# A change to a kernel

A Trainium2 kernel in Tile. Each change is traced through the code before it is run; then its result is given, and at the end why.

## The inputs

From the reference program:

~~~python
D_MODEL = 1024
BATCH = 1
SEQ = 128
DEPTH = 2
DEC_BATCH = 1
DEC_SEQ = 256
PAST_LEN = 128
GRID_W = 64
CONV_DIM = 512
CONV_K = 3
NA_HEADS = 8
NA_HD = 64
NA_WIN_R = 8
NA_WIN_C = 16
MLA_HEADS = 8
MLA_NOPE = 64
MLA_ROPE = 32
MLA_V = 64
Q_LORA = 256
KV_LORA = 128
FFN_DIM = 2816
N_BRANCH = 3
N_MOD = 9
ROPE_BASE = 10000.0
EPS = 1e-6
Q_BLOCK = 128
NEG_INF = -1e30
MLA_SCALE = (MLA_NOPE + MLA_ROPE) ** -0.5
NA_SCALE = NA_HD ** -0.5
IN_SPLITS = (CONV_DIM, CONV_DIM, CONV_DIM,
             NA_HEADS * NA_HD, NA_HEADS * NA_HD, NA_HEADS * NA_HD,
             Q_LORA, KV_LORA, MLA_ROPE,
             D_MODEL, D_MODEL, D_MODEL)
IN_DIM = 3 * CONV_DIM + 3 * NA_HEADS * NA_HD + Q_LORA + KV_LORA + MLA_ROPE + N_BRANCH * D_MODEL
kernel_name = "hybrid_diffusion_conv_na_mla_step"
~~~

The reference program's inputs, by name, type and shape:

~~~text
x_prompt: float32 [1, 128, 1024]
x_sample: float32 [1, 256, 1024]
cache_na_k: float32 [1, 2, 8, 128, 64]
cache_na_v: float32 [1, 2, 8, 128, 64]
cache_mla_ckv: float32 [1, 2, 128, 128]
cache_mla_krope: float32 [1, 2, 128, 32]
c: float32 [1, 1024]
c_ctx: float32 [1024]
w_ada: float32 [2, 1024, 9216]
b_ada: float32 [2, 9216]
norm_g: float32 [2, 3, 1024]
w_ffn1_gate: float32 [2, 1024, 2816]
w_ffn1_up: float32 [2, 1024, 2816]
w_ffn1_down: float32 [2, 2816, 1024]
w_ffn2_gate: float32 [2, 1024, 2816]
w_ffn2_up: float32 [2, 1024, 2816]
w_ffn2_down: float32 [2, 2816, 1024]
w_in: float32 [2, 1024, 6560]
conv_w: float32 [2, 3, 512]
conv_b: float32 [2, 512]
na_rpb: float32 [2, 8, 15, 31]
mla_qnorm: float32 [2, 256]
w_uq: float32 [2, 256, 768]
mla_kvnorm: float32 [2, 128]
w_ukv: float32 [2, 128, 1024]
w_conv_out: float32 [2, 512, 1024]
w_na_out: float32 [2, 512, 1024]
w_mla_out: float32 [2, 512, 1024]
w_o: float32 [2, 1024, 1024]
final_g: float32 [1024]
~~~

## The kernel

This version passes the check below.

~~~python
from contextlib import ExitStack
import numpy as np
import concourse.bass as bass
import concourse.tile as tile
from concourse import mybir
from concourse._compat import with_exitstack
F32 = mybir.dt.float32
F32R = mybir.dt.float32r
BF16 = mybir.dt.bfloat16
I32 = mybir.dt.int32
AF = mybir.ActivationFunctionType
ALU = mybir.AluOpType
AX = mybir.AxisListType
PSUM = bass.MemoryType.PSUM
P = 128
L = 2
D = 1024
KD = 8
F = 2816
KF = 22
NCTX = 128
NLAT = 256
TOK = NCTX + NLAT
PAST = 128
ALLK = TOK + PAST
GRID_W = 64
WIN_R, WIN_C = 8, 16
NMOD = 9
EPS = 1e-6
NA_SCALE = 0.125
MLA_SCALE = float(96 ** -0.5)
STREAMS = ((0, slice(0, NCTX)), (1, slice(NCTX, TOK)))
BPC = 8
RAW = 3
RAWA = 2
AHEAD = 3
SBUFS = AHEAD + 1
GROUP = 6
STEPS = {2: (0, 1, 0, 2, 1, 0), 3: (3, 2, 1, 4, 3, 2), 4: (5, 4, 3, 6, 5, 4), 5: (7, 6, 5, 7), 6: (6,), 7: (7,)}
START_STEPS = {4: (0, 1, 0, 2, 1, 0), 5: (3, 2, 1, 4, 3, 2), 6: (5, 4, 3, 6, 5, 4), 7: (7, 6, 5, 7, 6, 7)}
START = {0: 0, 1: 1, 3: 2, 5: 3}
O_B, O_C, O_X = 0, 512, 1024
O_Q, O_K, O_V = 1536, 2048, 2560
O_CQ, O_CKV, O_KR = 3072, 3328, 3456
O_G = 3488
SWAP = [8 + i if i < 8 else i - 8 for i in range(16)] + [24 + i if i < 8 else 8 + i for i in range(16)]
def plan():
    items = [("ahead", 1)]
    def blk(name, l, k, cols):
        items.append(("d", name, l, k * P, cols))
    def tile_of(name, l, kt, c0):
        for k in range(kt):
            blk(name, l, k, slice(c0, c0 + P))
    def place(name=None):
        items.append(("place", name))
    def ffn(l, n):
        g, u, dn = (f"w_ffn{1 + n // 2}_{x}" for x in ("gate", "up", "down"))
        start = (l, n) == (0, 0)
        for k in range(KD):
            if start and k in START:
                items.extend(("s", 0, m, START[k], i) for m in (1, 0) for i in range(2))
            for f in range(GROUP // 2):
                blk(g, l, k, slice(f * P, f * P + P))
                blk(u, l, k, slice(f * P, f * P + P))
        if start:
            items.append(("ahead", AHEAD))
        for f in range(GROUP // 2, KF):
            for k in range(KD):
                for name in (g, u):
                    blk(name, l, k, slice(f * P, f * P + P))
                if f > GROUP // 2 and k % 4 == 3:
                    place((l, n, "up"))
        for m in range(KD):
            for half in range(2):
                for k in range(half * KF // 2, (half + 1) * KF // 2):
                    blk(dn, l, k, slice(m * P, m * P + P))
                if m < KD - 1:
                    place()
    def mixers(l):
        kr = [O_KR + i for i in range(32)] + [O_KR + i for i in SWAP]
        for k in range(KD):
            for cols in (slice(O_CQ, O_CQ + P), slice(O_CQ + P, O_CKV), slice(O_CKV, O_KR), kr + kr,
                         slice(O_Q, O_Q + P), slice(O_Q + P, O_Q + 2 * P)):
                blk("w_in", l, k, cols)
        for base in (O_Q, O_K):
            for j in range(2 if base == O_Q else 0, 4):
                tile_of("w_in", l, KD, base + j * P)
        for j in range(4):
            blk("w_ukv", l, 0, [2 * j * 128 + 64 + x for x in range(64)]
                + [(2 * j + 1) * 128 + 64 + x for x in range(64)])
        conv = iter([(j, o) for j in range(4) for o in (O_C, O_X, O_B)])
        def query(h):
            q = [h * 96 + 64 + x for x in range(32)] + [h * 96 + 64 + x for x in SWAP]
            nope = [h * 96 + x for x in range(64)]
            for k in range(2):
                blk("w_uq", l, k, nope + q if h % 2 else q + nope)
            if h % 2 == 0:
                blk("w_ukv", l, 0, [(h + 1) * 128 + x for x in range(64)] + [h * 128 + x for x in range(64)])
        query(0)
        query(1)
        for i in (*range(8), *range(8, 18, 2)):
            if i + 2 < 8:
                query(i + 2)
            if i == 8:
                for k in range(KD):
                    for j in range(4):
                        blk("w_in", l, k, slice(O_V + j * P, O_V + j * P + P))
            for _ in range(FILL[i]):
                j, o = next(conv)
                tile_of("w_in", l, KD, o + j * P)
        for m in range(KD):
            for b in range(3):
                tile_of("w_in", l, KD, O_G + b * D + m * P)
                place()
            for name in ("w_conv_out", "w_na_out", "w_mla_out"):
                tile_of(name, l, 4, m * P)
            place()
        for m in range(KD):
            tile_of("w_o", l, KD, m * P)
    for l in range(L):
        ffn(l, 0)
        mixers(l)
        ffn(l, 2)
    return items
FILL = {0: 1, 1: 1, 2: 1, 3: 0, 4: 1, 5: 0, 6: 1, 7: 0, 8: 0, 10: 2, 12: 2, 14: 2, 16: 1}
def modulations():
    at = [x[1] for x in plan() if x[0] == "place"]
    up = max(i for i, x in enumerate(at) if x == (0, 0, "up"))
    first = [(0, 2), (0, 4), (0, 3)]
    rest = [(0, m) for m in (5, 7, 6, 8)] + [(1, m) for m in (1, 0, 2, 4, 3, 5, 7, 6, 8)]
    out = {}
    for vectors, lo, hi in ((first, 2, up), (rest, up + 1, int(len(at) * SPREAD))):
        tiles = [("a", *v, t) for v in vectors for t in range(KD)]
        for i, x in enumerate(tiles):
            out.setdefault(lo + i * (hi - lo) // len(tiles), []).append(x)
    return out
SPREAD = 0.8
ADA = modulations()
def chunks():
    items = plan()
    dense = [x for x in items if x[0] == "d"]
    dense += [dense[-1]] * (-len(dense) % BPC)
    order, n, done, ahead, places = [], 0, 0, 0, 0
    for x in items:
        if x[0] == "ahead":
            ahead = x[1]
        elif x[0] == "s":
            order.append(x)
        elif x[0] == "place":
            order.extend(ADA.get(places, []))
            places += 1
        else:
            while done * BPC < min((n // BPC + ahead + 1) * BPC, len(dense)):
                order.append(("d", dense[done * BPC:(done + 1) * BPC]))
                done += 1
            n += 1
    return order
def pack(inputs):
    order = chunks()
    out = np.empty((len(order), P, BPC * P), np.float32)
    for i, c in enumerate(order):
        if c[0] == "a":
            at = c[2] * D + c[3] * P
            out[i] = inputs["w_ada"][c[1], :, at:at + P].T
        elif c[0] == "s":
            at = c[2] * D + c[3] * 2 * P
            w = inputs["w_ada"][c[1], c[4] * D // 2:(c[4] + 1) * D // 2, at:at + 2 * P]
            out[i].reshape(P, 4, 2 * P)[:] = w.reshape(4, P, 2 * P).transpose(1, 0, 2)
        else:
            for b, (_, name, l, r, cols) in enumerate(c[1]):
                out[i, :, b * P:(b + 1) * P] = inputs[name][l][r:r + P, cols]
    return out
C_ID, C_ONE, C_CSE, C_CSO, C_CSK, C_PM, C_MASK, C_END = 0, 128, 256, 640, 1024, 1408, 1536, 1600
def constants():
    cst = np.zeros((P, C_END), np.float32)
    cst[:, C_ID:C_ID + P] = np.eye(P)
    cst[:, C_ONE:C_ONE + P] = 1.0
    inv = (1.0 / (np.float32(10000.0) ** (np.arange(8, dtype=np.float32) / np.float32(8)))).astype(np.float32)
    t = np.arange(NLAT)
    cos, sin = np.empty((32, NLAT), np.float32), np.empty((32, NLAT), np.float32)
    for half, pos in enumerate((t // GRID_W, t % GRID_W)):
        ang = pos.astype(np.float32)[None, :] * inv[:, None]
        for part, sign in ((0, -1.0), (1, 1.0)):
            r = half * 16 + part * 8
            cos[r:r + 8] = np.cos(ang)
            sin[r:r + 8] = sign * np.sin(ang)
    rope = np.zeros((64, TOK), np.float32)
    rope[:32, :NCTX] = 1.0
    rope[:32, NCTX:] = cos
    rope[32:, NCTX:] = sin
    cst[:, C_CSE:C_CSO] = np.concatenate([rope, np.ones((64, TOK), np.float32)])
    cst[:, C_CSO:C_CSK] = np.concatenate([np.ones((64, TOK), np.float32), rope])
    cst[:64, C_CSK:C_PM] = rope
    cst[:64, C_PM:C_MASK] = (np.arange(64)[:, None] % 32 == np.arange(P)[None, :] % 32)
    col = np.arange(GRID_W)
    start = np.clip(col - WIN_C // 2, 0, GRID_W - WIN_C)
    rel = col[None, :] - start[:, None]
    mask = np.where((rel >= 0) & (rel < WIN_C), 0.0, -1e30).astype(np.float32)
    cst[:, C_MASK:] = np.concatenate([mask, mask])
    return cst
V_C, V_BADA, V_NG, V_FG, V_CW, V_CB, V_QN, V_KN, V_END = 0, 16, 160, 208, 216, 240, 248, 252, 254
def vectors(x):
    def cols(a):
        return np.asarray(a).reshape(-1, P).T
    v = np.empty((P, V_END), np.float32)
    v[:, V_C:V_BADA:2] = cols(x["c_ctx"])
    v[:, V_C + 1:V_BADA:2] = cols(x["c"])
    v[:, V_BADA:V_NG] = cols(x["b_ada"])
    v[:, V_NG:V_FG] = cols(x["norm_g"])
    v[:, V_FG:V_CW] = cols(x["final_g"])
    v[:, V_CW:V_CB] = cols(x["conv_w"])
    v[:, V_CB:V_QN] = cols(x["conv_b"])
    v[:, V_QN:V_KN] = cols(x["mla_qnorm"])
    v[:, V_KN:] = cols(x["mla_kvnorm"])
    return v
class Ring:
    def __init__(self, order, size):
        self.order, self.size = order, size
        self.at = self.used = 0
class Weights:
    def __init__(self, nc, pool, src):
        self.nc, self.pool, self.src = nc, pool, src
        self.order = chunks()
        self.tiles = {}
        self.rings = {"raw": Ring([i for i, c in enumerate(self.order) if c[0] != "a"], RAW),
                      "rawa": Ring([i for i, c in enumerate(self.order) if c[0] == "a"], RAWA)}
        self.dense = [i for i, c in enumerate(self.order) if c[0] == "d"]
        self.adas = iter([i for i, c in enumerate(self.order) if c[0] in "as"])
        self.parts = {}
        self.split_at = 0
        self.n = 0
        self.ahead = 1
    def pump(self, tag, upto=None):
        ring = self.rings[tag]
        while ring.at < (upto or len(ring.order)):
            i = ring.order[ring.at]
            if self.order[i][0] == "s":
                self.tiles[i] = self.start.pop(0)
            elif ring.used < ring.size:
                self.tiles[i] = self.pool.tile([P, BPC * P], F32, tag=tag, bufs=ring.size, name=tag)
                ring.used += 1
            else:
                break
            self.nc.sync.dma_start(out=self.tiles[i], in_=self.src[i])
            ring.at += 1
    def release(self, i):
        tag = "rawa" if self.order[i][0] == "a" else "raw"
        del self.tiles[i]
        self.rings[tag].used -= 1
        self.pump(tag)
    def split(self, upto):
        nc = self.nc
        while self.split_at <= min(upto, len(self.dense) - 1):
            i = self.dense[self.split_at]
            raw = self.tiles[i]
            hi = self.pool.tile([P, BPC * P], F32R, tag="hi", bufs=SBUFS, name="hi")
            lo = self.pool.tile([P, BPC * P], F32R, tag="lo", bufs=SBUFS, name="lo")
            nc.scalar.copy(hi, raw)
            nc.vector.tensor_tensor(lo, raw, hi.bitcast(F32), op=ALU.subtract)
            self.parts[self.split_at] = (hi, lo)
            self.release(i)
            self.split_at += 1
    def prepare(self):
        self.split(self.n // BPC + self.ahead)
    def next(self, n=1):
        u, b = divmod(self.n, BPC)
        if b == 0:
            self.split(u + self.ahead)
            self.parts.pop(u - 1, None)
        assert b + n <= BPC
        self.n += n
        return tuple(x[:, b * P:(b + n) * P] for x in self.parts[u])
    def ada(self):
        i = next(self.adas)
        return i, self.order[i], self.tiles[i]
@with_exitstack
def step_kernel(ctx, tc, xT, cc, wst, cst_d, vec_d, rpb, ck_na, cv_na, ck_kv, ck_r, yd, o_k, o_v, o_ckv, o_kr):
    nc = tc.nc
    ctx.enter_context(tc.manual_schedule())
    base = ctx.enter_context(tc.tile_pool(name="base", bufs=1))
    psum = ctx.enter_context(tc.tile_pool(name="psum", bufs=8, space=PSUM))
    def ps():
        return psum.tile([P, 512], F32, tag="ps", name="ps")
    def wt(n=TOK):
        return base.tile([P, TOK], F32, tag="w", bufs=8, name="w")[:, :n]
    def small(n, dtype=F32):
        return base.tile([P, 16], dtype, tag="small", bufs=16, name="small")[:, :n]
    def mm3(out, w, x, start, stop):
        nc.tensor.matmul(out, w[0], x[0], start=start, stop=False)
        nc.tensor.matmul(out, w[0], x[1], start=False, stop=False)
        nc.tensor.matmul(out, w[1], x[0], start=False, stop=stop)
    def split(hi, lo, full):
        nc.scalar.copy(hi, full)
        nc.vector.tensor_tensor(lo, full, hi.bitcast(F32), op=ALU.subtract)
    cb = base.tile([P, 2, D], F32, name="cb")
    X = base.tile([P, KD, TOK], F32, name="X")
    vec = base.tile([P, V_END], F32, name="vec")
    cst = base.tile([P, C_END], F32, name="cst")
    nc.sync.dma_start(out=vec, in_=vec_d)
    nc.sync.dma_start(out=cst[:, :C_CSE], in_=cst_d[:, :C_CSE])
    ident = cst[:, C_ID:C_ID + P]
    ones = cst[:, C_ONE:C_ONE + P]
    W = Weights(nc, base, wst)
    up = base.tile([P, TOK + 4], F32, name="up")
    nc.gpsimd.memset(up, 0.0)
    mods = [base.tile([P, NMOD, KD, 2], F32, name=f"mod{l}") for l in range(L)]
    hh = base.tile([P, KD, TOK + 2], F32R, name="hh")
    hl = base.tile([P, KD, TOK + 2], F32R, name="hl")
    def add_bias(l, m, t, n):
        b = vec[:, V_BADA + (l * NMOD + m) * KD + t:][:, :n]
        mod = mods[l][:, m, t:t + n, :]
        nc.vector.tensor_tensor(mod, mod, b.unsqueeze(2).to_broadcast([P, n, 2]), op=ALU.add)
    def start_quarter(m, c, cz):
        acc = ps()
        for half in range(2):
            i, what, raw = W.ada()
            assert what == ("s", 0, m, c, half), (what, m, c, half)
            w = raw.rearrange("p (k n) -> p k n", k=4)
            for j in range(4):
                nc.tensor.matmul(acc[32 * j:32 * j + 32, 0:2 * P], cz[:, 4 * half + j, :], w[:, j, :],
                                 start=half == 0, stop=half == 1)
        t = wt(2 * P)
        nc.vector.tensor_copy(t, acc[:, 0:2 * P])
        def finish():
            tp = ps()
            for i in range(2):
                nc.tensor.transpose(tp[:, i * P:(i + 1) * P], t[:, i * P:(i + 1) * P], ident)
            nc.vector.tensor_reduce(mods[0][:, m, 2 * c:2 * c + 2, :],
                                    tp[:, 0:2 * P].rearrange("p (i j v) -> p i v j", i=2, j=4)[:, :, 0:2, :],
                                    axis=AX.X, op=ALU.add)
            add_bias(0, m, 2 * c, 2)
        return finish
    place = iter(range(10000))
    def ada():
        for _, l, m, t in ADA.get(next(place), []):
            i, what, w = W.ada()
            assert what == ("a", l, m, t), (what, l, m, t)
            for v in range(2):
                junk = base.tile([P, D], BF16, tag="junk", name="junk")
                nc.vector.scalar_tensor_tensor(junk, w, 1.0, cb[:, v], op0=ALU.mult, op1=ALU.mult,
                                               accum_out=mods[l][:, m, t, v:v + 1])
            W.release(i)
            if t == KD - 1:
                add_bias(l, m, 0, KD)
    def newton(v, y, a):
        nc.vector.tensor_scalar(a.bitcast(I32), v.bitcast(I32), 1, None, op0=ALU.logical_shift_right)
        nc.vector.tensor_scalar(y.bitcast(I32), a.bitcast(I32), -1, 0x5F3759DF, op0=ALU.mult, op1=ALU.add)
        for _ in range(3):
            nc.vector.tensor_tensor(a, y, y, op=ALU.mult)
            nc.vector.scalar_tensor_tensor(a, a, -0.5, v, op0=ALU.mult, op1=ALU.mult)
            nc.vector.scalar_tensor_tensor(y, a, 1.5, y, op0=ALU.add, op1=ALU.mult)
    def rsqrt(v, n):
        y = small(n)
        newton(v, y, small(n))
        return y
    def inverse_rms():
        ss = ps()
        for n, sq in enumerate(sums):
            nc.tensor.matmul(ss[:, :TOK], ones_r, sq, start=n == 0, stop=n == 1)
        v, a = wt(), wt()
        rb = base.tile([P, TOK], F32, tag="rb", name="rb")
        nc.vector.tensor_scalar(v, ss[:, :TOK], 1.0 / D, EPS, op0=ALU.mult, op1=ALU.add)
        newton(v, rb, a)
        return rb
    def rms_sums(parts):
        ss = ps()
        for j, (squares, _) in enumerate(parts):
            for i in range(3):
                for n, sq in enumerate(squares):
                    nc.tensor.matmul(ss[:, 3 * j + i:3 * j + i + 1], sq[:, i * P:(i + 1) * P], ones[:, 0:1],
                                     start=n == 0, stop=n == len(squares) - 1)
        n = 3 * len(parts)
        v = small(n)
        for j, (_, count) in enumerate(parts):
            nc.vector.tensor_scalar(v[:, 3 * j:3 * j + 3], ss[:, 3 * j:3 * j + 3], 1.0 / count, EPS,
                                    op0=ALU.mult, op1=ALU.add)
        y = rsqrt(v, n)
        return [y[:, 3 * j:3 * j + 3] for j in range(len(parts))]
    def everywhere(y):
        rb = ps()
        for i in range(3):
            nc.tensor.matmul(rb[:, i * P:(i + 1) * P], y[:, i:i + 1].to_broadcast([P, P]), ident, start=True, stop=True)
        return rb[:, :TOK]
    sumsq, sums = [], []
    ones_r = base.tile([P, P], F32R, name="ones_r")
    nc.scalar.copy(ones_r, ones)
    def split_squares():
        sums[:] = [base.tile([P, TOK], F32R, tag=x, name=x) for x in ("sqh", "sql")]
        split(sums[0], sums[1], sumsq[0])
    def add_square(t, last=False):
        if t == 0:
            sumsq[:] = [base.tile([P, TOK], F32, tag="acc", bufs=1, name="acc")]
            nc.scalar.activation(sumsq[0], X[:, 0, :], AF.Square)
        else:
            q = wt()
            nc.scalar.activation(q, X[:, t, :], AF.Square)
            if last:
                sumsq.append(q)
            else:
                nc.vector.tensor_tensor(sumsq[0], sumsq[0], q, op=ALU.add)
    A = {}
    def scales(l, idx, ts=slice(0, KD)):
        if ts.start == 0:
            A[0] = base.tile([P, KD, 2], F32, tag="A", bufs=2, name="A")
        m, g = mods[l], vec[:, V_NG + (l * 3 + idx) * KD:][:, ts]
        nc.vector.scalar_tensor_tensor(
            A[0][:, ts], m[:, 3 * idx + 1, ts], 1.0, g.unsqueeze(2).to_broadcast([P, ts.stop - ts.start, 2]),
            op0=ALU.add, op1=ALU.mult)
        b = m[:, 3 * idx, ts]
        nc.vector.tensor_copy(hh[:, ts, TOK:], b)
        nc.vector.tensor_tensor(hl[:, ts, TOK:], b, hh[:, ts, TOK:].bitcast(F32), op=ALU.subtract)
    def scaled(t):
        for s, sl in STREAMS:
            nc.scalar.activation(hh[:, t, sl], X[:, t, sl], AF.Copy, scale=A[0][:, t, s:s + 1])
        for s, sl in STREAMS:
            nc.vector.scalar_tensor_tensor(hl[:, t, sl], X[:, t, sl], A[0][:, t, s:s + 1],
                                           hh[:, t, sl].bitcast(F32), op0=ALU.mult, op1=ALU.subtract)
    def norm_tile(l, idx, t, rb):
        h = wt()
        nc.vector.tensor_tensor(h, X[:, t, :], rb, op=ALU.mult)
        yield
        for s, sl in STREAMS:
            nc.scalar.activation(h[:, sl], h[:, sl], AF.Identity, bias=mods[l][:, 3 * idx, t, s:s + 1],
                                 scale=A[0][:, t, s:s + 1])
        yield
        split(hh[:, t, :TOK], hl[:, t, :TOK], h)
        yield
    def first_group(l, idx, pool=None):
        steps = START_STEPS if pool else STEPS
        at_rms = 3 if pool else 1
        if pool:
            cz = pool.tile([P, KD, 32], F32, name="cz")
            nc.vector.memset(cz, 0.0)
            nc.scalar.activation(cz[:, :, 0:2], vec[:, V_C:V_BADA].rearrange("p (k v) -> p k v", v=2), AF.Silu)
        rest = {}
        def start(c):
            for finish in rest.pop(c):
                finish()
            scales(0, 0, slice(2 * c, 2 * c + 2))
            if c == 0:
                W.split(0)
            for t in (2 * c, 2 * c + 1):
                scaled(t)
            if c < 2:
                add_square(2 * c)
                add_square(2 * c + 1)
        out = [ps() for _ in range(GROUP)]
        for k in range(KD):
            if pool and k in START:
                rest[START[k]] = [start_quarter(m, START[k], cz) for m in (1, 0)]
                if k == 0:
                    start(0)
            for j, o in enumerate(out):
                if pool and k % 2 and k < KD - 1 and j == 2:
                    W.prepare()
                    start(k // 2 + 1)
                mm3(o[:, :TOK + 2], W.next(), (hh[:, k, :], hl[:, k, :]), k == 0, k == KD - 1)
            if pool and k == 2:
                for t in range(4, KD):
                    add_square(t)
                split_squares()
            if k == at_rms:
                rb = inverse_rms()
                tiles = [norm_tile(l, idx, t, rb) for t in range(KD)]
            for t in steps.get(k, ()):
                next(tiles[t])
        b = small(2 * GROUP)
        for j, o in enumerate(out):
            nc.vector.tensor_copy(b[:, 2 * j:2 * j + 2], o[:, TOK:TOK + 2])
        return out, rb, b
    def kt(h, k):
        return h[0][:, k, :TOK], h[1][:, k, :TOK]
    def dense_tile(h, n=KD, halfway=None):
        out = ps()
        for k in range(n):
            if halfway and k == n // 2:
                halfway()
            mm3(out[:, :TOK], W.next(), kt(h, k), k == 0, k == n - 1)
        return out
    def update(l, idx, half, following):
        g = base.tile([P, KD, 2], F32, tag="G", bufs=2, name="G")
        nc.vector.tensor_scalar(g, mods[l][:, 3 * idx + 2], half, None, op0=ALU.mult)
        def one(t, out):
            for s, sl in STREAMS:
                nc.vector.scalar_tensor_tensor(X[:, t, sl], out[:, sl], g[:, t, s:s + 1], X[:, t, sl],
                                               op0=ALU.mult, op1=ALU.add)
            W.prepare()
            add_square(t, not following and t == KD - 1)
            if following:
                scaled(t)
                if t == KD - 1:
                    split_squares()
            else:
                nc.scalar.activation(X[:, t, :], X[:, t, :], AF.Copy, scale=vec[:, V_FG + t:V_FG + t + 1])
        if following:
            scales(*following)
        return one
    def ffn(l, idx):
        h = hh, hl
        start = (l, idx) == (0, 0)
        if start:
            with tc.tile_pool(name="start", bufs=1, reuse_waits="tile") as pool:
                W.start = [pool.tile([P, BPC * P], F32, name=f"s{i}") for i in range(16)]
                for t, upto in ((0, 5), (2, 10), (4, 12), (6, 16)):
                    W.pump("raw", upto)
                    nc.sync.dma_start(out=X[:, t:t + 2, :], in_=xT[:, t:t + 2, :])
                W.pump("raw")
                out, rb, b = first_group(l, idx, pool)
            W.ahead = AHEAD
            W.pump("rawa")
            nc.scalar.dma_start(out=cb, in_=cc.unsqueeze(0).to_broadcast([P, 2, D]))
        else:
            out, rb, b = first_group(l, idx)
        with tc.tile_pool(name=f"ffn{l}{idx}", bufs=1, reuse_waits="tile") as pool:
            ah = pool.tile([P, KF, TOK], F32R, name="ah")
            al = pool.tile([P, KF, TOK], F32R, name="al")
            def act(f, g, u):
                s, p = wt(), wt()
                nc.scalar.activation(s, g[:, :TOK], AF.Silu)
                nc.vector.tensor_tensor(p, s, u[:, :TOK], op=ALU.mult)
                split(ah[:, f, :], al[:, f, :], p)
            def late(f):
                s, p = wt(), wt()
                nc.vector.tensor_tensor(s, out[2 * f][:, :TOK], rb, op=ALU.mult)
                nc.vector.tensor_tensor(p, out[2 * f + 1][:, :TOK], rb, op=ALU.mult)
                for i, sl in STREAMS:
                    nc.scalar.activation(s[:, sl], s[:, sl], AF.Silu, bias=b[:, 4 * f + i:4 * f + i + 1])
                for i, sl in STREAMS:
                    nc.vector.scalar_tensor_tensor(p[:, sl], p[:, sl], b[:, 4 * f + 2 + i:4 * f + 3 + i],
                                                   s[:, sl], op0=ALU.add, op1=ALU.mult)
                split(ah[:, f, :], al[:, f, :], p)
            def pair(f):
                g, u = ps(), ps()
                for k in range(KD):
                    x, xl = kt(h, k)
                    gw, uw = W.next(), W.next()
                    for i, (part, y) in enumerate(((0, x), (0, xl), (1, x))):
                        for o, w in ((g, gw), (u, uw)):
                            nc.tensor.matmul(o[:, :TOK], w[part], y, start=k == 0 and i == 0,
                                             stop=k == KD - 1 and i == 2)
                    if k == 3 and group:
                        group.pop(0)()
                    if f > GROUP // 2 and k % 4 == 3:
                        ada()
                return g, u
            group = [lambda f=f: late(f) for f in range(GROUP // 2)]
            if start:
                group[-1:] = [group[-1], lambda: nc.scalar.activation(cb, cb, AF.Silu)]
            for f in range(GROUP // 2, KF):
                act(f, *pair(f))
                if group:
                    group.pop(0)()
                if start and f == GROUP // 2 + 1:
                    nc.scalar.dma_start(out=cst[:, C_CSE:], in_=cst_d[:, C_CSE:])
            one = update(l, idx, 0.5, (l, 1) if idx == 0 else (l + 1, 0) if l + 1 < L else None)
            for t in range(KD):
                last = t == KD - 1
                one(t, dense_tile((ah, al), KF, None if last else ada))
                if not last:
                    ada()
    def mixers(l):
        h = hh, hl
        outer = ExitStack()
        keep = outer.enter_context(tc.tile_pool(name=f"keep{l}", bufs=1, reuse_waits="tile"))
        o_conv = keep.tile([P, 4, TOK], F32, name="o_conv")
        o_na = keep.tile([P, 4, TOK], F32, name="o_na")
        o_mla = keep.tile([P, 4, TOK], F32, name="o_mla")
        with tc.tile_pool(name=f"att{l}", bufs=1, reuse_waits="tile") as pool:
            attention(l, h, pool, o_conv, o_na, o_mla)
        with tc.tile_pool(name=f"mix{l}", bufs=1, reuse_waits="tile") as pool:
            parts = []
            for n, o in enumerate((o_conv, o_na, o_mla)):
                hi = pool.tile([P, 4, TOK], F32R, name=f"oh{n}")
                lo = pool.tile([P, 4, TOK], F32R, name=f"ol{n}")
                for j in range(4):
                    split(hi[:, j, :], lo[:, j, :], o[:, j, :])
                parts.append((hi, lo))
            zh = pool.tile([P, KD, TOK], F32R, name="zh")
            zl = pool.tile([P, KD, TOK], F32R, name="zl")
            for m in range(KD):
                gates = []
                for b in range(3):
                    g = dense_tile(h)
                    s = wt()
                    nc.scalar.activation(s, g[:, :TOK], AF.Sigmoid)
                    gates.append(s)
                    ada()
                z = None
                for b in range(3):
                    o = dense_tile(parts[b], 4)
                    p = gates[b]
                    nc.vector.tensor_tensor(p, p, o[:, :TOK], op=ALU.mult)
                    if z is not None:
                        nc.vector.tensor_tensor(p, z, p, op=ALU.add)
                    z = p
                split(zh[:, m, :], zl[:, m, :], z)
                ada()
            one = update(l, 1, 1.0, (l, 2))
            for t in range(KD):
                one(t, dense_tile((zh, zl)))
        outer.close()
    def attention(l, h, pool, o_conv, o_na, o_mla):
        kna = pool.tile([P, 4, ALLK], F32, tag="A8", bufs=3, name="kna")
        qna = pool.tile([P, 4, TOK], F32, name="qna")
        ckc = pool.tile([P, PAST], F32, name="ckc")
        R = pool.tile([64, ALLK], F32, name="R")
        nc.gpsimd.memset(R[32:64, TOK:], 0.0)
        nc.gpsimd.dma_start(out=kna[:, :, TOK:], in_=ck_na[l])
        nc.gpsimd.dma_start(out=ckc, in_=ck_kv[l])
        nc.gpsimd.dma_start(out=R[0:32, TOK:], in_=ck_r[l])
        biases = {}
        def bias(heads):
            for hd in heads:
                t = biases[hd] = pool.tile([P, 2, TOK], F32, tag="C3", bufs=2, name="bias")
                nc.gpsimd.memset(t[:, :, NLAT:], 0.0)
                nc.gpsimd.dma_start(out=t[:, :, 0:NLAT], in_=rpb[l, hd])
            for hd in heads:
                for qt in range(2):
                    d = biases[hd][:, qt, 0:NLAT].rearrange("p (r c) -> p r c", r=4)
                    nc.gpsimd.tensor_tensor(d, d, cst[:, C_MASK:C_END].unsqueeze(1).to_broadcast([P, 4, 64]),
                                            op=ALU.add)
        low, rb, b = first_group(l, 1)
        cq = [wt(), wt()]
        ckv_raw = wt()
        krp = wt()
        qs, q2, ks = wt(), wt(), wt()
        def late(j, t, sq=None):
            nc.vector.tensor_tensor(t, low[j][:, :TOK], rb, op=ALU.mult)
            for i, sl in STREAMS:
                nc.scalar.activation(t[:, sl], t[:, sl], AF.Identity, bias=b[:, 2 * j + i:2 * j + i + 1],
                                     scale=NA_SCALE if j >= 4 else 1.0)
            if sq is not None:
                nc.scalar.activation(sq, t, AF.Square)
        def query(j):
            o = dense_tile(h)
            nc.scalar.activation(qna[:, j, :], o[:, :TOK], AF.Copy, scale=NA_SCALE)
        def key(j):
            o = dense_tile(h)
            nc.scalar.copy(kna[:, j, :TOK], o[:, :TOK])
        query(2)
        late(0, cq[0], qs)
        late(1, cq[1], q2)
        nc.vector.tensor_tensor(qs, qs, q2, op=ALU.add)
        late(2, ckv_raw, ks)
        query(3)
        late(3, krp)
        nc.vector.tensor_tensor(R[:, :TOK], krp[0:64, :], cst[0:64, C_CSK:C_PM], op=ALU.mult)
        nc.sync.dma_start(out=o_kr[l], in_=krp[0:32, 0:NCTX])
        key(0)
        rms = rms_sums([([qs], 256), ([ks], 128)])
        nc.vector.tensor_scalar(b[:, 8:12], b[:, 8:12], NA_SCALE, None, op0=ALU.mult)
        late(4, qna[:, 0, :])
        late(5, qna[:, 1, :])
        key(1)
        key(2)
        rq, rk = [everywhere(y) for y in rms]
        ckh = pool.tile([P, ALLK], F32R, name="ckh")
        ckl = pool.tile([P, ALLK], F32R, name="ckl")
        split(ckh[:, TOK:], ckl[:, TOK:], ckc)
        ckv = wt()
        nc.vector.scalar_tensor_tensor(ckv, ckv_raw, vec[:, V_KN + l:][:, :1], rk,
                                       op0=ALU.mult, op1=ALU.mult)
        nc.sync.dma_start(out=o_ckv[l], in_=ckv[:, 0:NCTX])
        cqh = pool.tile([P, 2, TOK], F32R, tag="C3", bufs=2, name="cqh")
        cql = pool.tile([P, 2, TOK], F32R, tag="C3", bufs=2, name="cql")
        for j in range(2):
            nc.vector.scalar_tensor_tensor(cq[j], cq[j], vec[:, V_QN + 2 * l + j:][:, :1], rq,
                                           op0=ALU.mult, op1=ALU.mult)
        split(ckh[:, :TOK], ckl[:, :TOK], ckv)
        for j in range(2):
            split(cqh[:, j, :], cql[:, j, :], cq[j])
        key(3)
        nc.sync.dma_start(out=o_k[l], in_=kna[:, :, 0:NCTX])
        def na_values():
            v = na["v"] = pool.tile([P, 4, 512], F32, tag="A8", bufs=3, name="vna")
            nc.gpsimd.dma_start(out=v[:, 3, :], in_=cv_na[l])
            vps = [ps() for _ in range(3)]
            for k in range(KD):
                wh, wl = W.next(4)
                for i, o in enumerate(vps):
                    xh, xl = (x[:, i * P:(i + 1) * P] for x in kt(h, k))
                    nc.tensor.matmul(o, xh, wh, start=k == 0, stop=False)
                    nc.tensor.matmul(o, xl, wh, start=False, stop=False)
                    nc.tensor.matmul(o, xh, wl, start=False, stop=k == KD - 1)
            for i, o in enumerate(vps):
                nc.scalar.copy(v[:, i, :], o)
            nc.sync.dma_start(out=o_v[l], in_=v[:, 0, :])
        def conv_steps():
            for j in range(4):
                c = dense_tile(h)
                cs = wt()
                nc.scalar.copy(cs, c[:, :TOK])
                yield
                x = dense_tile(h)
                u = up
                nc.vector.tensor_tensor(u[:, 1:1 + NCTX], cs[:, :NCTX], x[:, :NCTX], op=ALU.mult)
                nc.vector.tensor_tensor(u[:, 3 + NCTX:3 + TOK], cs[:, NCTX:], x[:, NCTX:TOK], op=ALU.mult)
                y = o_conv[:, j, :]
                def w(i):
                    return vec[:, V_CW + (l * 3 + i) * 4 + j:][:, :1]
                for s, sl in STREAMS:
                    at, n = sl.start + 2 * s, sl.stop - sl.start
                    nc.vector.tensor_scalar(y[:, sl], u[:, at:at + n], w(0), vec[:, V_CB + l * 4 + j:][:, :1],
                                            op0=ALU.mult, op1=ALU.add)
                    for i in (1, 2):
                        nc.vector.scalar_tensor_tensor(y[:, sl], u[:, at + i:at + i + n], w(i), y[:, sl],
                                                       op0=ALU.mult, op1=ALU.add)
                yield
                b = dense_tile(h)
                nc.vector.tensor_tensor(y, y, b[:, :TOK], op=ALU.mult)
                yield
        conv = conv_steps()
        probs, probsT, queries, mla, na = {}, {}, {}, {}, {}
        def scores(heads):
            near = heads[0] >= 8
            scale = 1.0 if near else MLA_SCALE
            operands, tiles = [], []
            for i in heads:
                if near:
                    r, j = slice(64 * (i % 2), 64 * (i % 2) + 64), i % 8 // 2
                    operands.append((qna[r, j, :], kna[r, j, :]))
                else:
                    operands.append((queries.pop(i), mla["k"][:, i % 4, :]))
                s = ps(), ps()
                tiles.append((s[0][:, :TOK], s[1][:, :TOK], s[0][:, TOK:]))
            for j in range(3):
                for (q, k), s in zip(operands, tiles):
                    if j < 2:
                        nc.tensor.matmul(s[j], q[:, NCTX + j * P:NCTX + (j + 1) * P], k[:, NCTX:], start=True, stop=True)
                    else:
                        nc.tensor.matmul(s[2], q[:, :NCTX], k[:, :NCTX], start=True, stop=True)
            cols = [slice(0, TOK), slice(TOK, 2 * TOK), slice(2 * TOK, 2 * TOK + NCTX)]
            n = 3 * len(heads)
            mx, nm, sm, rs = small(n), small(n), small(n), small(n)
            for a, (i, s) in enumerate(zip(heads, tiles)):
                probs[i] = pool.tile([P, 2 * TOK + NCTX], F32, tag="prob", bufs=2, name="prob")
                for j in range(3):
                    m = mx[:, 3 * a + j:3 * a + j + 1]
                    if near and j < 2:
                        nc.vector.tensor_tensor_reduce(
                            out=probs[i][:, cols[j]], in0=s[j], in1=biases[i % 8][:, j, :], scale=1.0, scalar=-3.0e38,
                            op0=ALU.add, op1=ALU.max, accum_out=m)
                    else:
                        nc.vector.tensor_reduce(m, s[j], axis=AX.X, op=ALU.max)
            nc.vector.tensor_scalar(nm, mx, -scale, None, op0=ALU.mult)
            for a, (i, s) in enumerate(zip(heads, tiles)):
                for j in range(3):
                    c = 3 * a + j
                    src = probs[i][:, cols[j]] if near and j < 2 else s[j]
                    nc.scalar.activation(probs[i][:, cols[j]], src, AF.Exp, bias=nm[:, c:c + 1], scale=scale,
                                         accum_out=sm[:, c:c + 1])
            nc.vector.reciprocal(rs, sm)
            for a, i in enumerate(heads):
                for j in range(3):
                    c = 3 * a + j
                    p = probs[i][:, cols[j]]
                    nc.vector.tensor_scalar(p, p, rs[:, c:c + 1], None, op0=ALU.mult)
                biases.pop(i - 8, None)
        def transposed(i):
            p = probs.pop(i)
            t = pool.tile([P, 7, P], F32, tag="probT", bufs=2, name="probT")
            for lo_, n in ((0, 3), (3, 4)):
                o = ps()
                for j in range(n):
                    nc.tensor.transpose(o[:, j * P:(j + 1) * P], p[:, (lo_ + j) * P:(lo_ + j + 1) * P], ident)
                nc.scalar.copy(t[:, lo_:lo_ + n, :], o[:, :n * P].rearrange("p (j c) -> p j c", j=n))
            probsT[i] = t
        def values(i):
            hd = i % 8
            v, dst = (na["v"], o_na) if i >= 8 else (mla["v"], o_mla)
            o = ps()
            t = [probsT.pop(i), probsT.pop(i + 1)]
            def lhs(tok, e):
                return v[:, tok, 64 * (hd + e):64 * (hd + e) + 64]
            for kk in range(3):
                for e in range(2):
                    nc.tensor.matmul(o[64 * e:64 * e + 64, NCTX:TOK], lhs(1 + kk, e), t[e][:, kk:kk + 4:3, :],
                                     start=kk == 0, stop=kk == 2)
            for e in range(2):
                nc.tensor.matmul(o[64 * e:64 * e + 64, :NCTX], lhs(0, e), t[e][:, 6, :], start=True, stop=True)
            nc.vector.tensor_copy(dst[:, hd // 2, :], o[:, :TOK])
        def mla_values():
            v = mla["v"] = pool.tile([P, 4, 512], F32, tag="A8", bufs=3, name="vmla")
            wh, wl = W.next(4)
            for i in range(4):
                o = ps()
                xh, xl = ckh[:, i * P:(i + 1) * P], ckl[:, i * P:(i + 1) * P]
                nc.tensor.matmul(o, xh, wh, start=True, stop=False)
                nc.tensor.matmul(o, xl, wh, start=False, stop=False)
                nc.tensor.matmul(o, xh, wl, start=False, stop=True)
                (nc.scalar.copy if i % 2 else nc.vector.tensor_copy)(v[:, i, :], o)
        def mla_query(hd):
            if hd == 0:
                k = mla["k"] = pool.tile([P, 4, ALLK], F32, tag="A8", bufs=3, name="kmla")
                kr = ps()
                nc.tensor.matmul(kr, cst[0:64, C_PM:C_MASK], R, start=True, stop=True)
                nc.scalar.copy(k[0:64, 0::2, :], kr[0:64, :].unsqueeze(1).to_broadcast([64, 2, ALLK]))
                nc.scalar.copy(k[64:128, 1::2, :], kr[64:128, :].unsqueeze(1).to_broadcast([64, 2, ALLK]))
            o = dense_tile((cqh, cql), 2)
            q = pool.tile([P, TOK], F32, tag="qmla", bufs=3, name="qmla")
            cs = cst[:, C_CSO:C_CSK] if hd % 2 else cst[:, C_CSE:C_CSO]
            nc.vector.tensor_tensor(q, o[:, :TOK], cs, op=ALU.mult)
            queries[hd] = q
            if hd % 2 == 0:
                o = ps()
                mm3(o, W.next(), (ckh, ckl), True, True)
                nc.scalar.copy(mla["k"][64:128, hd % 4, :], o[64:128, :])
                nc.scalar.copy(mla["k"][0:64, hd % 4 + 1, :], o[0:64, :])
        mla_values()
        mla_query(0)
        mla_query(1)
        for i in range(8):
            scores([i])
            if i + 2 < 8:
                mla_query(i + 2)
            if i == 6:
                bias([0, 1])
            for _ in range(FILL[i]):
                next(conv)
            if i >= 3 and i % 2:
                values(i - 3)
            if i >= 1:
                transposed(i - 1)
        for i in range(8, 18, 2):
            if i > 8:
                transposed(i - 2)
                transposed(i - 1)
            if i < 16:
                scores([i, i + 1])
                if i < 14:
                    bias([i - 6, i - 5])
            if i == 8:
                transposed(7)
                na_values()
            for _ in range(FILL[i]):
                next(conv)
            values(i - 2)
        assert next(conv, None) is None
    for l in range(L):
        ffn(l, 0)
        mixers(l)
        ffn(l, 2)
    out = [[ps(), ps()] for _ in range(3)]
    def turn(ts):
        for t in ts:
            for i in range(3):
                o = out[i][t // 4][:, t % 4 * P:t % 4 * P + P]
                nc.tensor.transpose(o, X[:, t, i * P:(i + 1) * P], ident)
    turn(range(4))
    [r] = rms_sums([(sumsq, D)])
    turn(range(4, KD))
    y = X.rearrange("p t c -> p (t c)").rearrange("p (i h c) -> p i h c", i=3, h=2)
    for i in range(3):
        nc.scalar.activation(y[:, i, 0, :], out[i][0], AF.Copy, scale=r[:, i:i + 1])
        nc.vector.tensor_scalar(y[:, i, 1, :], out[i][1], r[:, i:i + 1], None, op0=ALU.mult)
        nc.sync.dma_start(out=yd[:, i], in_=y[:, i])
def kernel(**inputs):
    import concourse.bacc as bacc
    from concourse.bass_utils import run_bass_kernel_spmd as run
    x = {k: np.asarray(v) for k, v in inputs.items()}
    xall = np.concatenate([x["x_prompt"][0], x["x_sample"][0]], axis=0)
    col, row = np.arange(GRID_W), np.arange(NLAT // GRID_W)
    dc = np.clip(col[None, :] - col[:, None] + WIN_C - 1, 0, 2 * WIN_C - 2)
    dr = row[None, :] - row[:, None] + WIN_R - 1
    rpb = x["na_rpb"][:, :, dr[:, None, :, None], dc[None, :, None, :]].reshape(L, 8, 2, P, NLAT)
    arrays = {
        "xT": xall.T.reshape(KD, P, TOK).transpose(1, 0, 2),
        "cc": np.stack([x["c_ctx"], x["c"][0]]),
        "wst": pack(x),
        "cst": constants(),
        "vec": vectors(x),
        "rpb": rpb.transpose(0, 1, 3, 2, 4),
        "ck_na": x["cache_na_k"][0].transpose(0, 1, 3, 2).reshape(L, 4, P, PAST).transpose(0, 2, 1, 3),
        "cv_na": x["cache_na_v"][0].transpose(0, 2, 1, 3).reshape(L, PAST, 512),
        "ck_kv": x["cache_mla_ckv"][0].transpose(0, 2, 1),
        "ck_r": x["cache_mla_krope"][0].transpose(0, 2, 1),
    }
    arrays = {k: np.ascontiguousarray(v) for k, v in arrays.items()}
    outs = {"y": (P, 3, 2, 512), "o_k": (L, P, 4, NCTX), "o_v": (L, NCTX, 512), "o_ckv": (L, P, NCTX),
            "o_kr": (L, 32, NCTX)}
    nc = bacc.Bacc("TRN2", target_bir_lowering=False, num_devices=1)
    args = [nc.dram_tensor(k, v.shape, F32, kind="ExternalInput").ap() for k, v in arrays.items()]
    args += [nc.dram_tensor(k, s, F32, kind="ExternalOutput").ap() for k, s in outs.items()]
    with tile.TileContext(nc) as tc:
        step_kernel(tc, *args)
    r = run(nc, [arrays], core_ids=[0]).results[0]
    y = r["y"].reshape(P, 3, D).transpose(1, 0, 2).reshape(TOK, D)
    na_k = r["o_k"].transpose(0, 2, 1, 3).reshape(L, 8, 64, NCTX).transpose(0, 1, 3, 2)
    na_v = r["o_v"].reshape(L, NCTX, 8, 64).transpose(0, 2, 1, 3)
    return (y[:NCTX][None], y[NCTX:][None], na_k[None], na_v[None],
            r["o_ckv"].transpose(0, 2, 1)[None], r["o_kr"].transpose(0, 2, 1)[None])
~~~

## The check

Each version is built for the chip and then run in the instruction-level simulator with its race detector on. The run must end, and the outputs must be finite and agree with the reference within bounds. A version can fail by a data race, a semaphore race, a deadlock, NaN or inf, wrong values, a read of memory that it has not written, or a refusal by the build. The simulator fills memory that was never written with NaN and refuses most reads of bytes that still belong to an earlier tile. Tile gives a tile its slot at its first write; tiles of one tag take their slots in the order in which the code first writes them, while other ready work may be reordered; a deadlock over slots is found when the kernel is built.

## Change 1, to the kernel above

~~~diff
--- before.py
+++ after.py
@@ -37,15 +37,16 @@
 SBUFS = AHEAD + 1
 GROUP = 6
 STEPS = {2: (0, 1, 0, 2, 1, 0), 3: (3, 2, 1, 4, 3, 2), 4: (5, 4, 3, 6, 5, 4), 5: (7, 6, 5, 7), 6: (6,), 7: (7,)}
-START_STEPS = {4: (0, 1, 0, 2, 1, 0), 5: (3, 2, 1, 4, 3, 2), 6: (5, 4, 3, 6, 5, 4), 7: (7, 6, 5, 7, 6, 7)}
-START = {0: 0, 1: 1, 3: 2, 5: 3}
+START_STEPS = {5: (0, 1, 0, 2, 1, 0, 3), 6: (2, 1, 4, 3, 2, 5, 4, 3, 6), 7: (5, 4, 7, 6, 5, 7, 6, 7)}
+START = {(0, 0): ((0,), (0, 0)), (0, 2): ((1,), (0, 5)), (1, 0): ((2, 3), (1, 2)), (3, 0): ((4, 5), (3, 2)),
+         (5, 0): ((6, 7), (5, 2))}
 O_B, O_C, O_X = 0, 512, 1024
 O_Q, O_K, O_V = 1536, 2048, 2560
 O_CQ, O_CKV, O_KR = 3072, 3328, 3456
 O_G = 3488
 SWAP = [8 + i if i < 8 else i - 8 for i in range(16)] + [24 + i if i < 8 else 8 + i for i in range(16)]
 def plan():
-    items = [("ahead", 1)]
+    items = [("ahead", 0)]
     def blk(name, l, k, cols):
         items.append(("d", name, l, k * P, cols))
     def tile_of(name, l, kt, c0):
@@ -57,9 +58,11 @@
         g, u, dn = (f"w_ffn{1 + n // 2}_{x}" for x in ("gate", "up", "down"))
         start = (l, n) == (0, 0)
         for k in range(KD):
-            if start and k in START:
-                items.extend(("s", 0, m, START[k], i) for m in (1, 0) for i in range(2))
             for f in range(GROUP // 2):
+                if start and (k, 2 * f) in START:
+                    items.extend(("s", 0, m, t) for t in START[k, 2 * f][0] for m in (1, 0))
+                    if f:
+                        items.append(("ahead", 1))
                 blk(g, l, k, slice(f * P, f * P + P))
                 blk(u, l, k, slice(f * P, f * P + P))
         if start:
@@ -163,9 +166,9 @@
             at = c[2] * D + c[3] * P
             out[i] = inputs["w_ada"][c[1], :, at:at + P].T
         elif c[0] == "s":
-            at = c[2] * D + c[3] * 2 * P
-            w = inputs["w_ada"][c[1], c[4] * D // 2:(c[4] + 1) * D // 2, at:at + 2 * P]
-            out[i].reshape(P, 4, 2 * P)[:] = w.reshape(4, P, 2 * P).transpose(1, 0, 2)
+            at = c[2] * D + c[3] * P
+            w = inputs["w_ada"][c[1], :, at:at + P]
+            out[i].reshape(P, KD, P)[:] = w.reshape(KD, P, P).transpose(1, 0, 2)
         else:
             for b, (_, name, l, r, cols) in enumerate(c[1]):
                 out[i, :, b * P:(b + 1) * P] = inputs[name][l][r:r + P, cols]
@@ -304,31 +307,36 @@
     up = base.tile([P, TOK + 4], F32, name="up")
     nc.gpsimd.memset(up, 0.0)
     mods = [base.tile([P, NMOD, KD, 2], F32, name=f"mod{l}") for l in range(L)]
+    spool = []
     hh = base.tile([P, KD, TOK + 2], F32R, name="hh")
     hl = base.tile([P, KD, TOK + 2], F32R, name="hl")
     def add_bias(l, m, t, n):
         b = vec[:, V_BADA + (l * NMOD + m) * KD + t:][:, :n]
         mod = mods[l][:, m, t:t + n, :]
         nc.vector.tensor_tensor(mod, mod, b.unsqueeze(2).to_broadcast([P, n, 2]), op=ALU.add)
-    def start_quarter(m, c, cz):
-        acc = ps()
-        for half in range(2):
-            i, what, raw = W.ada()
-            assert what == ("s", 0, m, c, half), (what, m, c, half)
-            w = raw.rearrange("p (k n) -> p k n", k=4)
-            for j in range(4):
-                nc.tensor.matmul(acc[32 * j:32 * j + 32, 0:2 * P], cz[:, 4 * half + j, :], w[:, j, :],
-                                 start=half == 0, stop=half == 1)
-        t = wt(2 * P)
-        nc.vector.tensor_copy(t, acc[:, 0:2 * P])
+    def start_tiles(ts, cz):
+        acc, n = ps(), len(ts)
+        for a, t in enumerate(ts):
+            for m in (1, 0):
+                i, what, raw = W.ada()
+                assert what == ("s", 0, m, t), (what, m, t)
+                w = raw.rearrange("p (k n) -> p k n", k=KD)
+                at = slice((n * m + a) * P, (n * m + a + 1) * P)
+                for k in range(KD):
+                    j = k % 4
+                    nc.tensor.matmul(acc[32 * j:32 * j + 32, at], cz[:, k, :], w[:, k, :], start=k < 4, stop=k >= 4)
+        x = spool[0].tile([P, 4 * P], F32, tag="st", bufs=2, name="st")[:, :2 * n * P]
+        nc.vector.tensor_copy(x, acc[:, :2 * n * P])
         def finish():
             tp = ps()
-            for i in range(2):
-                nc.tensor.transpose(tp[:, i * P:(i + 1) * P], t[:, i * P:(i + 1) * P], ident)
-            nc.vector.tensor_reduce(mods[0][:, m, 2 * c:2 * c + 2, :],
-                                    tp[:, 0:2 * P].rearrange("p (i j v) -> p i v j", i=2, j=4)[:, :, 0:2, :],
-                                    axis=AX.X, op=ALU.add)
-            add_bias(0, m, 2 * c, 2)
+            for i in range(2 * n):
+                nc.tensor.transpose(tp[:, i * P:(i + 1) * P], x[:, i * P:(i + 1) * P], ident)
+            for m in range(2):
+                nc.vector.tensor_reduce(mods[0][:, m, ts[0]:ts[0] + n, :],
+                                        tp[:, n * m * P:n * (m + 1) * P].rearrange(
+                                            "p (i j v) -> p i v j", i=n, j=4)[:, :, 0:2, :],
+                                        axis=AX.X, op=ALU.add)
+                add_bias(0, m, ts[0], n)
         return finish
     place = iter(range(10000))
     def ada():
@@ -433,27 +441,45 @@
             nc.vector.memset(cz, 0.0)
             nc.scalar.activation(cz[:, :, 0:2], vec[:, V_C:V_BADA].rearrange("p (k v) -> p k v", v=2), AF.Silu)
         rest = {}
-        def start(c):
-            for finish in rest.pop(c):
-                finish()
-            scales(0, 0, slice(2 * c, 2 * c + 2))
-            if c == 0:
+        if pool:
+            spool[:] = [pool]
+            warm = pool.tile([P, 512], BF16, name="warm")
+            nc.vector.memset(warm, 0.0)
+            def busy(n):
+                o = ps()
+                for _ in range(n):
+                    nc.tensor.matmul(o, warm[:, 0:P], warm, start=True, stop=True)
+            busy(10)
+        def start(ts, finish):
+            finish()
+            n = len(ts)
+            scales(0, 0, slice(ts[0], ts[0] + n))
+            if ts[0] == 0:
                 W.split(0)
-            for t in (2 * c, 2 * c + 1):
+            for t in ts:
                 scaled(t)
-            if c < 2:
-                add_square(2 * c)
-                add_square(2 * c + 1)
+            if ts[0] < 4:
+                for t in ts:
+                    add_square(t)
         out = [ps() for _ in range(GROUP)]
         for k in range(KD):
-            if pool and k in START:
-                rest[START[k]] = [start_quarter(m, START[k], cz) for m in (1, 0)]
-                if k == 0:
-                    start(0)
+            if pool and k == 2:
+                for t in (4, 6):
+                    nc.sync.dma_start(out=X[:, t:t + 2, :], in_=xT[:, t:t + 2, :])
             for j, o in enumerate(out):
-                if pool and k % 2 and k < KD - 1 and j == 2:
-                    W.prepare()
-                    start(k // 2 + 1)
+                if pool and (k, j) in START:
+                    ts, at = START[k, j]
+                    if 0 < ts[0] < 4:
+                        nc.sync.dma_start(out=X[:, ts[0]:ts[-1] + 1, :], in_=xT[:, ts[0]:ts[-1] + 1, :])
+                    rest[at] = ts, start_tiles(ts, cz)
+                    if k == 0:
+                        busy(4)
+                if pool and (k, j) in rest:
+                    if k and k < KD - 1:
+                        W.prepare()
+                    start(*rest.pop((k, j)))
+                    if (k, j) == (0, 0):
+                        busy(6)
                 mm3(o[:, :TOK + 2], W.next(), (hh[:, k, :], hl[:, k, :]), k == 0, k == KD - 1)
             if pool and k == 2:
                 for t in range(4, KD):
@@ -501,9 +527,8 @@
         if start:
             with tc.tile_pool(name="start", bufs=1, reuse_waits="tile") as pool:
                 W.start = [pool.tile([P, BPC * P], F32, name=f"s{i}") for i in range(16)]
-                for t, upto in ((0, 5), (2, 10), (4, 12), (6, 16)):
-                    W.pump("raw", upto)
-                    nc.sync.dma_start(out=X[:, t:t + 2, :], in_=xT[:, t:t + 2, :])
+                W.pump("raw", 2)
+                nc.sync.dma_start(out=X[:, 0, :], in_=xT[:, 0, :])
                 W.pump("raw")
                 out, rb, b = first_group(l, idx, pool)
             W.ahead = AHEAD
@@ -846,9 +871,17 @@
             for i in range(3):
                 o = out[i][t // 4][:, t % 4 * P:t % 4 * P + P]
                 nc.tensor.transpose(o, X[:, t, i * P:(i + 1) * P], ident)
-    turn(range(4))
-    [r] = rms_sums([(sumsq, D)])
-    turn(range(4, KD))
+    turn(range(2))
+    ss = ps()
+    for n, sq in enumerate(sumsq):
+        for i in range(3):
+            nc.tensor.matmul(ss[:, 3 * n + i:3 * n + i + 1], sq[:, i * P:(i + 1) * P], ones[:, 0:1],
+                             start=True, stop=True)
+    v0, v = small(3), small(3)
+    nc.vector.tensor_scalar(v0, ss[:, 0:3], 1.0 / D, EPS, op0=ALU.mult, op1=ALU.add)
+    nc.vector.scalar_tensor_tensor(v, ss[:, 3:6], 1.0 / D, v0, op0=ALU.mult, op1=ALU.add)
+    r = rsqrt(v, 3)
+    turn(range(2, KD))
     y = X.rearrange("p t c -> p (t c)").rearrange("p (i h c) -> p i h c", i=3, h=2)
     for i in range(3):
         nc.scalar.activation(y[:, i, 0, :], out[i][0], AF.Copy, scale=r[:, i:i + 1])
~~~

### Trace

1. The diff in order.
- Constants: `START_STEPS` reordered over k=5..7; `START` is now keyed by (k, j). `plan()` begins with ahead 0, emits ("s",0,m,t), and sets ahead 1 at f=1.
- `pack`: an s chunk holds one 128-column tile for all 8 k.
- `start_tiles` replaces `start_quarter`: one PSUM bank `acc`, one `tp`, pool tag "st" with 2 slots.
- `first_group`: tile `warm`, `busy` matmuls, a new `start(ts, finish)`, and X DMAs moved inside the loop.
- `ffn`: `W.pump("raw", 2)`, the DMA of X[:,0], then the full pump.
- Tail: the two sums of squares go to separate columns of `ss` and are added on VectorE.

2. Does the chunk order match its consumers? `chunks()` by hand: s(t0,m1), s(t0,m0), d0 at n=0. At f=1 come s(t1)×2, then ahead=1, and n=2 gives a bound of 16, so d1. At k=1: four s (t2, t3); n=8 gives d2; n=16 gives d3. At k=3: four s; n=24 gives d4. At k=5: four s; n=32 gives d5; n=40 gives d6. `start_tiles` runs `for a, t` and inside it `for m in (1, 0)`, the same nesting as `for t ... for m in (1, 0)` in the plan. The asserts hold. The s count is 2+2+4+4+4=16, and `W.start` has 16 tiles.

3. Can `self.tiles[i]` be missing? Raw size is 3. The full pump loads d0, s, s, d1, four s and d2 (used=3), and stops at d3. `W.split(0)` releases d0, so d3 and four s follow. The first `next()` runs `split(0 + self.ahead)` with ahead still 1, which needs d1: loaded at position 5. Its release admits d4 and the last four s. At (1,2) `prepare` has n=8 and splits d2, admitting d5. n=16 splits d3 (admits d6), n=24 splits d4 (d7), n=32 splits d5 (d8), n=40 splits d6 (d9). At n=48, ahead=3 asks for d7..d9, all three present. Every s of t=4..7 is loaded before (3,0). Closed.

4. Do the four hi/lo slots suffice? Parts 0..3 take the first four. d4 at n=24 reuses part 0, last read at n=7; d5 at n=32 reuses part 1, last read at n=15. d9 at n=48 reuses part 5, last read at n=47. Each awaited reader precedes the write in code, so no cycle.

5. Can the sync queue block itself? The d3 DMA waits for both readers of d0, and d4 for both readers of d1. Those splits need earlier DMAs only; X[:,1] is issued behind d4, but the d1 split does not read X. X[:,2:4] is issued at (1,0), when d4 is the last raw DMA, and d5 waits on the split at (1,2), which sits ahead of `scaled(2)`. X[:,4:8] is issued at k=2 behind d5, whose slot comes from the d2 split. No loop.

6. Is every part of X and hh written before its read? start((0,)) at (0,0) reads X0, issued in `ffn`. start((1,)) at (0,5) reads X1, issued at (0,2). start((2,3)) at (1,2) reads X2..3, issued at (1,0). The `add_square(t)` calls for t=4..7 come after the j loop of k=2, while their DMAs are issued at the top of k=2. hh[:,1] is ready before k=1, 2..3 before k=2, 4..5 at (3,2), and 6..7 at (5,2). `split_squares` at k=2 follows all eight squares.

7. Do the accumulating matmuls of `acc` lose a partial sum? The Trainium skill's PSUM page says that `first_mm` clears written-bits over the bank in the written quadrants, not data. For one tile, k=0..3 start quadrants 0..3 and k=4..7 add to them. The next tile starts only after the previous one finished k=7; its clear strikes completed columns, which keep their data. For n=2, columns are (2m+a)·128, up to 512, exactly one bank. For n=1 they reach 256. `x` copies columns `:2 * n * P`, all written in four quadrants.

8. Does `finish` decode the right layout? Transposed column 32j+v sits in block n·m+a. The reduce slices n·m·128 to n·(m+1)·128, rearranges with i=n, j=4, v=32, keeps v 0:2 and yields [P,n,2,4] to [P,n,2]. Packing gives w[:,k,:] rows k·128+p, the layout of `cz[:, k, :]`. Bias is added for m=0 and 1. `scales` then gets slice(0,1), which allocates A[0]; slice(1,2) and later ones write into it, with [P,n,2] broadcasts that fit.

9. Does the new step schedule overwrite hh too early? Occurrences: tile 0 three at k=5; tile 1 two at k=5, one at k=6; tiles 2 and 3 one at k=5, two at k=6; tile 4 two and one; tiles 5 and 6 one and two; tile 7 three at k=7. That is three each. A third step always follows the matmuls of its own k, tile 7 included. The last part of A is written at (5,2), before the steps of k=5.

10. Are PSUM slots enough, and are `busy` matmuls legal? The six `out` tiles take slots as first written, complete at (0,5). Afterwards one `acc`, then one `tp`, then `ss` at k=3 fit the other two. At (0,5) five outs, the drained `acc` and `tp` fit. `warm` is zeroed on VectorE; bf16 [P,128] by [P,512] gives one fp32 bank. The busy tile has no reader, but its next occupant is first written by TensorE as well, and MATMULs complete in program order.

11. Tag "st" and space. x of t=0 is read by its finish before x of (2,3) reuses the slot; later ones likewise. The start pool in bytes: 65536 (s) + 1024 (cz) + 1024 (warm) + 4096 (st) = 71680. The base pool sums to about 130824, giving 202504 against about 208 KiB. The attention phase's 62464 plus keep's 18432 is larger than the start pool. It fits.

12. Tail. `sumsq` holds two tiles after the last update, since `last` is true at t=7 without `following`. Each `ss` column has one matmul with start and stop, so clears lose nothing. v0 = s0/D + EPS and v = s1/D + v0, the same total as before; one PSUM and one SBUF input are legal on VectorE. `r` is [P,3], sliced `r[:, i:i+1]`. `turn(range(2))` touches three banks, `ss` one, and the rest three: seven.

13. Weighing. No candidate fault survives. The riskiest new access is `self.tiles[i]` for s chunks behind the three-slot ring, closed by `W.split(0)` and the first `next()`, whose releases pump all 16. The remaining doubt lies in the never-read busy bank. The forecast is a pass.

Verdict before the run: it passes the check (chance of passing: 90 in 100).

### Result

The version passed the check.

## Why change 1 passed

A near version read memory that it had not written, or went out of bounds:

~~~text
RuntimeError: Attempt to read data for sbuf tensor X_64 (id: 7) accessed memory that's uninitialized
~~~

From that version to this one:

~~~diff
--- before.py
+++ after.py
@@ -464,8 +464,11 @@
         out = [ps() for _ in range(GROUP)]
         for k in range(KD):
+            if pool and k == 2:
+                for t in (4, 6):
+                    nc.sync.dma_start(out=X[:, t:t + 2, :], in_=xT[:, t:t + 2, :])
             for j, o in enumerate(out):
                 if pool and (k, j) in START:
                     ts, at = START[k, j]
-                    if ts[0]:
+                    if 0 < ts[0] < 4:
                         nc.sync.dma_start(out=X[:, ts[0]:ts[-1] + 1, :], in_=xT[:, ts[0]:ts[-1] + 1, :])
                     rest[at] = ts, start_tiles(ts, cz)
~~~

The place that could most easily break is the input load of `X`, which this change moves, all but X[:, 0, :], out of `ffn` and into the `k` loop of `first_group`. Tiles 4 to 7 have two readers there, besides `norm_tile` from k=6 on. `scaled(t)` runs at (3, 2) and (5, 2), but `for t in range(4, KD): add_square(t)` runs earlier, after the `j` loop of k=2, because `inverse_rms()` at k=3 needs all eight squares. The line that keeps it right is `if pool and k == 2:` at the top of the loop body, with DMAs of X[:, 4:6] and X[:, 6:8]. They precede the squares in code, so the read depends on them.

The near version had `if ts[0]:` and no load at k=2. By `START`, tiles 4 and 5 were then loaded at (3, 0) and tiles 6 and 7 at (5, 0), both after the squares. The message names `X_64` as uninitialized. It names no instruction; likely the `AF.Square` activation of X[:, 4, :].

The deciding rule comes from the code and the message: where dependency tracking alone orders the two, a read that is to see a load's data needs that load earlier in program order, since dependency tracking orders a read only behind writes already traced. Tiles 0 to 3 are loaded before both readers: X0 in `ffn`, X1 at (0, 2), X2 and X3 at (1, 0).

On a chip. No chip run of this version is shown, and a pass in the simulator leaves that open.

The trace in hindsight. The forecast was right. Step 6 decided it: it placed the `add_square` calls for t=4..7 after the `j` loop of k=2 and their DMAs "at the top of k=2", which are the lines that differ from the near version. One clause of step 13 is false: the releases of `W.split(0)` and the first `next()` pump only the last eight `s` chunks, since the two pumps in `ffn` load the first eight, as step 3 has it; all 16 are loaded in time either way. The recount agrees on the chunk order, three norm steps per tile, 71680 and 130824 bytes, and seven PSUM tiles in the tail. Step 13 ranked the `s` chunk tiles as the riskiest access, though the near version broke on `X`, which step 6 had closed. The run settles, for the simulator, the doubt about the never-read `busy` bank.

To carry over. When an up-front load is split and moved into a loop, find the earliest reader of each piece, including side readers such as a sum of squares that runs ahead of the main consumer, and check that each load precedes it in code.
